# A change to a kernel

A Trainium2 kernel in Tile. Each change is traced through the code before it is run; then its result is given, and at the end why.

## The inputs

From the reference program:

~~~python
D_MODEL = 1024
BATCH = 1
SEQ = 512
DEPTH = 1
N_META = 16
RWKV_HEAD_DIM = 64
RWKV_HEADS = D_MODEL // RWKV_HEAD_DIM
RWKV_WIDTH = RWKV_HEADS * RWKV_HEAD_DIM
DECAY_LORA = 64
AAA_LORA = 64
GATE_LORA = 160
RWKV_LN_EPS = 64e-5
DIFF_HEAD_DIM = 64
DIFF_HEADS = D_MODEL // (2 * DIFF_HEAD_DIM)
DIFF_V_DIM = 2 * DIFF_HEAD_DIM
DIFF_QK_WIDTH = 2 * DIFF_HEADS * DIFF_HEAD_DIM
DIFF_V_WIDTH = DIFF_HEADS * DIFF_V_DIM
ROPE_THETA = 500000.0
ROPE_DIM = DIFF_HEAD_DIM // 4
D_FF = 4 * D_MODEL
N_BRANCH = 2
Q_BLOCK = 128
NORM_EPS = 1e-5
SUBLN_EPS = 1e-5
RWKV_COLS = 3 * RWKV_WIDTH + DECAY_LORA + AAA_LORA + GATE_LORA
DIFF_COLS = 2 * DIFF_QK_WIDTH + DIFF_V_WIDTH
GATE_COLS = N_BRANCH * D_MODEL
N_IN = RWKV_COLS + DIFF_COLS + GATE_COLS
kernel_name = "hybrid_rwkv7_diffattn_gated_block"
_first_inputs = setup_inputs
_narrow_inputs = setup_inputs
~~~

The reference program's inputs, by name, type and shape:

~~~text
x: float32 [1, 512, 1024]
meta_tokens: float32 [16, 1024]
norm_mix_w: float32 [1, 1024]
w_in: float32 [1, 1024, 8480]
rwkv_mu: float32 [1, 3360]
rwkv_w0: float32 [1, 1024]
rwkv_w2: float32 [1, 64, 1024]
rwkv_a0: float32 [1, 1024]
rwkv_a2: float32 [1, 64, 1024]
rwkv_g2: float32 [1, 160, 1024]
rwkv_k_k: float32 [1, 1024]
rwkv_k_a: float32 [1, 1024]
rwkv_r_k: float32 [1, 16, 64]
rwkv_ln_w: float32 [1, 1024]
rwkv_ln_b: float32 [1, 1024]
rwkv_w_o: float32 [1, 1024, 1024]
diff_lq1: float32 [1, 64]
diff_lk1: float32 [1, 64]
diff_lq2: float32 [1, 64]
diff_lk2: float32 [1, 64]
diff_subln_w: float32 [1, 128]
diff_w_o: float32 [1, 1024, 1024]
w_out: float32 [1, 1024, 1024]
norm_mlp_w: float32 [1, 1024]
mlp_w1: float32 [1, 1024, 4096]
mlp_w2: float32 [1, 4096, 1024]
final_norm_w: float32 [1024]
~~~

## The kernel

This version passes the check below. Parts that the changes do not touch are left out, as marked.

~~~python
import math
from contextlib import ExitStack, nullcontext
import numpy as np
import concourse.bass as bass
import concourse.tile as tile
from concourse import mybir
from concourse._compat import with_exitstack
F32 = mybir.dt.float32
F32R = mybir.dt.float32r
BF16 = mybir.dt.bfloat16
AF = mybir.ActivationFunctionType
ALU = mybir.AluOpType
AX = mybir.AxisListType
PSUM = bass.MemoryType.PSUM
DRAM = bass.MemoryType.DRAM
P = 128
# ... lines 17 to 22 left out
PT = 576
PH = PT // 2
OFF = PT - T
NC = 9
C = 64
DFF = 4 * D
C_W = 3072
C_Q = 3360
C_G = 6432
EXPC = math.exp(-0.5)
LAM0 = 0.8 - 0.6 * math.exp(-0.3 * 0)
NORM_EPS = 1e-5
ROOT = 32.0
GN_EPS = 64e-5
R_NM, R_MU, R_W0, R_A0, R_KK, R_KA, R_RK, R_LW, R_LB, R_NF, R_SUB = 0, 8, 35, 43, 51, 59, 67, 75, 83, 91, 99
NROW = 100
K_ID, K_MSK, K_BLK, K_RST, K_CAU, K_COS, K_SIN = 0, 128, 193, 321, 385, 513, 513 + 528
KN = K_SIN + 528
def constants():
    k = np.zeros((P, KN), np.float32)
    p = np.arange(P)
    k[:, K_ID:K_ID + P] = np.eye(P, dtype=np.float32)
    t = np.arange(C)
    k[:, K_MSK:K_MSK + C + 1] = (p % C)[:, None] < np.arange(C + 1)[None]
    k[:, K_BLK:K_BLK + P] = (p // C)[:, None] == (p // C)[None]
    k[:, K_CAU:K_CAU + P] = np.where(p[None] <= p[:, None], 0.0, -3.3895313892515355e38)
    k[:, K_RST:K_RST + C] = t != 0
    inv = np.float32(500000.0) ** (-np.arange(0, 16, 2, dtype=np.float32) / np.float32(16))
    ang = (np.arange(T, dtype=np.float32)[None] * inv.astype(np.float32)[:, None]).astype(np.float32)
    sgn = np.where((p % 16) < 8, -1.0, 1.0)[:, None]
# ... lines 53 to 59 stand in the diff
    nc = tc.nc
    const = ctx.enter_context(tc.tile_pool(name="const", bufs=1))
    dram = ctx.enter_context(tc.tile_pool(name="dram", bufs=1, space=DRAM))
    wtiles = {}
    def load_raw(w, k0, nk, c0, ncol, pool, tag, bufs):
        t = pool.tile([P, nk * ncol], F32, tag=tag, name=tag, bufs=bufs)
        v = t.rearrange("p (k c) -> p k c", k=nk)
        nc.sync.dma_start(out=v, in_=w[k0 * P:(k0 + nk) * P, c0:c0 + ncol].rearrange("(k p) c -> p k c", p=P))
        return v
    def weights(w, k0, nk, c0, ncol, how=None, lo_eng=None):
        pool, tag, per, nraw, nsp = how or wtiles["how"]
        out = []
        for k in range(0, nk, per):
            hi, lo = split(load_raw(w, k0 + k, per, c0, ncol, pool, tag + "raw", nraw), pool, tag, lo_eng, nsp)
            out += [(hi[:, i, :], lo[:, i, :]) for i in range(per)]
        return out
    def split(src, pool, tag, lo_eng=None, bufs=2):
        n = math.prod(src.shape[1:])
        hi, lo = (pool.tile([P, n], F32R, tag=tag + x, name=tag + x, bufs=bufs) for x in ("hi", "lo"))
        if len(src.shape) == 3:
            hi, lo = (x.rearrange("p (a b) -> p a b", b=src.shape[-1]) for x in (hi, lo))
        split_to(src, hi, lo, lo_eng)
        return hi, lo
    def split_to(src, hi, lo, lo_eng=None):
        nc.scalar.activation(out=hi, in_=src, func=AF.Copy)
        (lo_eng or nc.vector).tensor_tensor(out=lo, in0=src, in1=hi.bitcast(F32), op=ALU.subtract)
    def mm(o, l, r, start, stop):
        return nc.tensor.matmul(o, lhsT=l, rhs=r, start=start, stop=stop)
    def mm3(outs, l_hi, l_lo, r_hi, r_lo, start, stop):
        for ps, cs in outs:
            mm(ps, l_hi, r_hi[:, cs], start, False)
        for ps, cs in outs:
            mm(ps, l_hi, r_lo[:, cs], False, False)
        for ps, cs in outs:
# ... lines 94 to 97 left out
    for i in range(4):
        t = p0.tile([P, D], F32, tag="xt", name="xt", bufs=4)
        nc.sync.dma_start(out=t, in_=ins["x"][0, P * i:P * (i + 1), :])
        xt.append(t)
# ... lines 102 to 111 left out
    nc.scalar.activation(out=blk_r, in_=kt[:, 0:P], func=AF.Copy)
    blk = blk_r.bitcast(F32)
    rst = const.tile([P, PT], BF16, name='rst')
    nc.vector.tensor_copy(rst.rearrange('p (a b) -> p a b', b=C), kt[:, P:P + C].unsqueeze(1).to_broadcast((P, NC, C)))
# ... lines 116 to 137 left out
    with p0stack, tc.tile_pool(name="ps0", bufs=3, space=PSUM) as ps0:
        rows = p0.tile([P, P], F32, name="rows", bufs=1)
        nc.vector.memset(rows, 0.0)
        def row(r, n, ap):
            nc.sync.dma_start(out=rows[r:r + n, 0:ap.shape[-1]], in_=ap)
        def vec(name):
            a = ins[name]
            while len(a.shape) > 1 and name != "rwkv_r_k":
# ... lines 146 to 180 left out
        for j in range(NT):
            ps = tps[j] if j < 2 else turned(j)
            w = par[:, R_NM + j:R_NM + j + 1]
            for dst, src in ((slice(M, T), ps), (slice(0, M), pm[:, j, :])):
                nc.scalar.activation(out=h_hi[j][:, dst], in_=src, func=AF.Copy, scale=w)
# ... lines 186 to 193 left out
        nc.vector.tensor_reduce(out=l2, in_=lp, axis=AX.X, op=ALU.add)
        nc.scalar.activation(out=l2, in_=l2, func=AF.Exp)
        nc.vector.tensor_tensor(out=lam, in0=l2[:, 0:1], in1=l2[:, 1:2], op=ALU.subtract)
        nc.vector.tensor_scalar(out=lam, in0=lam, scalar1=LAM0, scalar2=None, op0=ALU.add)
    full = slice(0, S)
    HALVES = (slice(0, TH), slice(TH, T))
    w_in = ins["w_in"][0]
    od_d = dram.tile([P, NT, S], F32, name="od_d")
    or_d = dram.tile([P, NT, S], F32, name="or_d")
    with tc.using_default_side("right"):
        gpool = hstack.enter_context(tc.tile_pool(name="gpool", bufs=1))
        early = hstack.enter_context(tc.tile_pool(name="early", bufs=1))
    th_d = dram.tile([P, 2 * NT, S], F32, name="th_d")
    q_d = dram.tile([P, NT, S], F32, name="q_d")
    kv_d = [dram.tile([P, NT, T], F32, name=n) for n in ("k_d", "v_d")]
    with tc.tile_pool(name="pd", bufs=1) as pd_, tc.tile_pool(name="pe", bufs=1) as pe_, tc.tile_pool(name="pr", bufs=1) as pr_, tc.tile_pool(name="psg", bufs=2, space=PSUM) as psg, tc.tile_pool(name="psr", bufs=2, space=PSUM) as psr, tc.manual_schedule(engines={mybir.EngineType.PE}):
        def bank_r(tag, bufs):
            return (psg if tag == "gm" else psr).tile([P, S], F32, tag=tag, name=tag, bufs=bufs)
        def sm():
            return bank_r("sm", 1)
        def py():
            return bank_r("py", 1)
        def gm():
            return bank_r("gm", 2)
        dbanks = [0]
        def dense_bank():
            i = dbanks[0] % 4
            dbanks[0] += 1
            return psf.tile([P, S], F32, tag=f"fil{i}", name="fil") if i < 2 else psj.tile([P, S], F32, tag=f"pj{i}", name="pj")
        def cv(t):
# ... lines 224 to 237 stand in the diff
        wa_lo = early.tile([P, PT], F32R, name="wa_lo")
        g_hi, g_lo, g_end = (early.tile([P, S], F32R, name=n) for n in ("g_hi", "g_lo", "g_end"))
        w2z = pe_.tile([P, 2, P], F32R, name="w2z")
        nc.vector.tensor_scalar(out=w2z, in0=kc[:, 0:2 * P].rearrange("p (a b) -> p a b", a=2) if K_BLK >= 2 * P else par[:, 0:1].unsqueeze(2).to_broadcast((P, 2, P)), scalar1=0.0, scalar2=None, op0=ALU.mult)
        GS = {}
        projected, prepared, finished, inverted, chained = {}, {}, {}, {}, {}
        def shifted(pss, halves, dst, mc, m=P):
            o = T - dst.shape[-1]
            last = None
            for ps, cs in zip(pss, halves):
                n = cs.stop - cs.start
                sh = early.tile([P, TH + 1], F32, tag="sh", name="sh", bufs=2)
                if last is None:
                    nc.gpsimd.memset(sh[:m, 0:1], 0.0)
                else:
                    nc.gpsimd.tensor_copy(sh[:m, 0:1], last[:m, ln:ln + 1])
                last, ln = sh, n
                nc.scalar.activation(out=sh[:m, 1:n + 1], in_=ps[:m], func=AF.Copy, scale=par[:m, mc:mc + 1])
                a = max(o - cs.start, 0)
                nc.vector.scalar_tensor_tensor(out=dst[:, cs.start + a - o:cs.stop - o], in0=ps[:m, a:n], scalar=par2[:m, mc:mc + 1], in1=sh[:m, a:n], op0=ALU.mult, op1=ALU.add)
        LATE = (slice(M - 2, M + 254), slice(M + 254, T))
        def job_wa():
            def evac(pss):
                wa = early.tile([P, PT], F32, tag="ks", name="wa", bufs=2)
                nc.vector.memset(wa[:, 0:OFF], 0.0)
                shifted(pss, HALVES, wa[:, OFF:PT], R_MU + 24)
                nc.scalar.activation(out=wa[0:64, OFF:PT], in_=wa[0:64, OFF:PT], func=AF.Tanh)
                for i in range(2):
                    r = slice(64 * i, 64 * i + 64)
                    for q in range(2):
                        nc.scalar.activation(out=twice[i][64 * q:64 * q + 64, :], in_=wa[r, :], func=AF.Copy)
# ... lines 269 to 271 left out
        def job_g(i):
            m = (P, 32)[i]
            def evac(pss):
                assert 0 not in inverted and "s4" not in projected
                g = pe_.tile([P, 32, 32], F32, tag="s4", name="g", bufs=3).rearrange("p a b -> p (a b)")[:m, 0:S]
# ... lines 277 to 281 left out
                else:
                    for q in (0, 64):
                        nc.scalar.activation(out=g_end[q:q + 32, :], in_=g, func=AF.Copy)
# ... lines 285 to 287 left out
        def job_p(grp, which, pr):
            ct = 2 * grp + pr
            a = "rkv".index(which)
            def evac(pss):
# ... lines 292 to 298 left out
                projected[which, grp, pr] = (pe["t"] + 2.5, t)
            return a * D + P * ct, LATE if which == "r" else HALVES, evac
        def job_f(c0, cuts, dst, func, scale):
            def evac(pss):
                t = gpool.tile([P, T], F32, tag="th", name="th", bufs=2)
# ... lines 304 to 311 left out
        for grp in range(1, 4):
            need += [(w, grp, pr) for w, pr in (("k", 0), ("r", 0), ("k", 1), ("r", 1), ("v", 0), ("v", 1))]
        other = []
        real = (slice(M, T),)
        for h in range(NT):
            other.append((C_Q + P * h, real, q_d[:, h, :], AF.Copy, 0.125))
            for i in range(2):
                other.append((C_Q + D * (i + 1) + P * h, HALVES, kv_d[i][:, h, :], AF.Copy, 1.0))
        for m in range(2 * NT):
            other.append((C_G + P * m, real, th_d[:, m, :], AF.Tanh, 0.5))
        def allowed(n):
            if n[0] == "g" or n[1] == 0:
                return True
            if n[0] == "k":
                return (n[1] - 1, n[2]) in prepared
            return n[1] == 1 or n[1] - 2 in finished
        def jobs():
            yield job_wa()
            while need or other:
                if need and (allowed(need[0]) or not other):
                    if not allowed(need[0]):
                        yield None
                        continue
                    n = need.pop(0)
                    yield job_g(n[1]) if n[0] == "g" else job_p(n[1], n[0], n[2])
                else:
                    yield job_f(*other.pop(0))
        def wide():
            source = jobs()
            raws, splits = [], []
            over = False
            def more():
                while True:
                    job = next(source, "end")
                    if job == "end":
                        return
                    if job is None:
                        yield None
                        continue
                    box = []
                    for k in range(0, NT, 2):
                        yield job, box, k
# ... lines 354 to 367 stand in the diff
                    c, raw = raws.pop(0)
                    splits.append((c, split(raw, gpool, "w", nc.gpsimd, 4)))
                    load()
                if not splits:
                    if over:
                        return
                    yield None
                    continue
                ((c0, cuts, evac), box, k0), (hi, lo) = splits[0]
                if k0 == 0:
                    box += [dense_bank()[:, 0:cs.stop - cs.start] for cs in cuts]
                for l, r in ((hi, h_hi), (hi, h_lo), (lo, h_hi)):
                    for i in range(2):
                        k = k0 + i
                        for ps, cs in zip(box, cuts):
                            mm(ps, l[:, i, :], r[k][:, cs], k == 0 and l is hi and r is h_hi, k == NT - 1 and l is lo)
                            if not (i and l is lo and ps is box[-1]):
                                yield 0.00046 * ps.shape[-1]
                if k0 == NT - 2:
                    evac(box)
                splits.pop(0)
                yield 0.00046 * box[-1].shape[-1]
        def group(grp):
            G = {"n": grp}
# ... lines 392 to 398 stand in the diff
        def until(d, *keys):
            def at(k):
                v = d[k]
                return v[0] if isinstance(v, tuple) else v
            return lambda: all(k in d and at(k) <= pe["t"] for k in keys)
        def prepare(grp, pr, G):
            ct = 2 * grp + pr
            ctc = slice(P * ct, P * (ct + 1))
            yield until(projected, ("k", grp, pr))
            ks = projected["k", grp, pr][1]
            def col(r, t=par):
                return t[:, r + ct:r + ct + 1]
            def temp(name):
                return pr_.tile([P, 640], F32, tag="tt", name=name, bufs=2)
            kk = pd_.tile([P, PT], F32, tag="kk", name="kk", bufs=1)
            nc.scalar.activation(out=kk, in_=ks, func=AF.Copy, scale=col(R_KK))
            sq = temp("sq")[:, 0:PT]
            nc.scalar.activation(out=sq, in_=kk, func=AF.Square)
            raw = pr_.tile([P, 2, P], F32, tag="raw", name="raw")
            for i, name in enumerate(("rwkv_w2", "rwkv_a2")):
                for q in (0, 64):
                    nc.sync.dma_start(out=raw[q:q + 64, i, :], in_=ins[name][0, :, ctc])
            w2 = pe_.tile([P, 2, P], F32R, tag="w2", name="w2")
            nc.scalar.activation(out=w2, in_=raw, func=AF.Copy)
            for i in range(2):
                r = slice(64 - 64 * i, 128 - 64 * i)
                nc.scalar.activation(out=w2z[64 * i:64 * i + 64, i, :], in_=raw[64 * i:64 * i + 64, i, :], func=AF.Copy)
                nc.vector.tensor_tensor(out=w2[r, i, :], in0=raw[r, i, :], in1=w2[r, i, :].bitcast(F32), op=ALU.subtract)
            yield 2.2
            ps = gm()
# ... lines 429 to 431 left out
            nrm = pe_.tile([P, 5, 2], F32, tag="nrm", name="nrm", bufs=2)
            nc.vector.tensor_scalar(out=nrm, in0=ps[:, 0:10].rearrange("p (a b) -> p a b", b=2), scalar1=1e-24, scalar2=None, op0=ALU.max)
            nc.gpsimd.tensor_tensor(out=nrm, in0=nrm, in1=halfs[:, 0:10].rearrange("p (a b) -> p a b", b=2), op=ALU.pow)
            def low_rank(a, dst, bias):
                for i in range(2):
                    ps = gm()[:, 0:PH]
# ... lines 438 to 443 left out
            if grp == 0 and pr == 0:
                yield until(projected, "wa")
            ld = pd_.tile([P, PT], F32, tag="ld", name="ld", bufs=1)
            yield from low_rank(0, ld, col(R_W0, par2))
# ... lines 448 to 451 left out
            nc.scalar.activation(out=nrb, in_=nrm.unsqueeze(3).to_broadcast((P, 5, 2, C)), func=AF.Copy, scale=-1.0)
            E = pd_.tile([P, NC, C + 1], F32, tag="E", name="E")
# ... lines 454 to 456 left out
            nc.gpsimd.tensor_copy(G["eC"][:, pr, :], E[:, :, C])
            yield 3.5
            pk = gm()
            for b in range(4):
                turn_over(pk[:, P * b:P * (b + 1)], nrb[:, b, :, :], ident)
            nc.vector.tensor_tensor(out=kk[:, 0:S], in0=pk, in1=kk[:, 0:S], op=ALU.mult)
            pk = gm()
            turn_over(pk[:, 0:C], nrb[64:128, 4, :, :], ident[64:128, 64:128])
            nc.vector.tensor_tensor(out=kk[:, S:PT], in0=pk[:, 0:C], in1=kk[:, S:PT], op=ALU.mult)
            yield 0.6
            BK = pe_.tile([P, NC, 2, C], F32, tag="BK", name="BK", bufs=1)
            av = temp("av")[:, 0:PT]
            yield from low_rank(1, av, col(R_A0, par2))
            t = temp("t")[:, 0:PT]
            nc.scalar.activation(out=t, in_=av, func=AF.Identity, scale=col(R_KA, par2), bias=col(R_KK, par2))
            nc.vector.tensor_tensor(out=BK[:, :, 1, :], in0=cv(t), in1=cv(ks), op=ALU.mult)
            nc.scalar.activation(out=av, in_=av, func=AF.Identity, scale=-0.5, bias=halfs[:, 0:1])
            nc.vector.tensor_tensor(out=BK[:, :, 0, :], in0=cv(av), in1=cv(kk), op=ALU.mult)
            prepared[grp, pr] = True
            return BK, kk, ld, E
        def masked(out, ps, m, n):
            nc.vector.tensor_tensor(out=out, in0=ps, in1=m.unsqueeze(1).to_broadcast((out.shape[0], n, m.shape[-1])), op=ALU.mult)
        def products(grp, pr, G, BK, kk, ld, E):
            ct = 2 * grp + pr
            ND, N21 = G["ND"], G["N21"]
            yield until(projected, ("r", grp, pr))
            kkv, ei, rs = cv(kk), cv(ld), projected["r", grp, pr][1]
            AR, GR, KB = G["AR"], G["GR"], G["KB"]
            for r, q in ((slice(0, 64), 0), (slice(64, 128), 2)):
                nc.vector.tensor_tensor(out=AR[r, :, pr, q, :], in0=kkv[r], in1=E[r, :, 0:C], op=ALU.mult)
            nc.vector.tensor_tensor(out=AR[:, 1:NC, pr, 1, :], in0=cv(rs), in1=E[:, 1:NC, 1:C + 1], op=ALU.mult)
            nc.vector.scalar_tensor_tensor(out=cv(rs), in0=cv(rs), scalar=par[:, R_RK + ct:R_RK + ct + 1], in1=BK[:, 1:NC, 1, :], op0=ALU.mult, op1=ALU.mult)
            nc.vector.tensor_tensor(out=BK, in0=BK, in1=ei.unsqueeze(2).to_broadcast((P, NC, 2, C)), op=ALU.mult)
            De = pr_.tile([P, 640], F32, tag="tt", name="De", bufs=2)[:, 0:S].rearrange("p (c k) -> p c k", k=C)
# ... lines 491 to 497 stand in the diff
                rk = slice(64 - 64 * h, 128 - 64 * h)
                ra, rb = slice(64 * h, 64 * h + 32), slice(64 * h + 32, 64 * h + 64)
                for c0 in (1, 5):
                    cs = slice(c0, c0 + 4)
                    ps = gm().rearrange("p (c b t) -> p c b t", c=4, b=2)
                    for c in range(4):
                        ms(ps[:, c, :, :], BK[r, c0 + c, :, :], AR[r, c0 + c, pr, h:h + 2, :], True, True)
                    nc.scalar.activation(out=ND[ra, cs, pr, :], in_=ps[b0, :, h, 0:32], func=AF.Copy)
                    nc.scalar.activation(out=ND[rb, cs, pr, :], in_=ps[b1, :, h, 32:64], func=AF.Copy)
                    nc.scalar.activation(out=N21[ra, cs, pr, :], in_=ps[b0, :, h, 32:64], func=AF.Copy)
                    masked(AR[rk, cs, pr, 2 * h, :], ps[64:128, :, h, :], m_str[64:128], 4)
                    masked(GR[:, c0 - 1:c0 + 3, pr, h, :], ps[:, :, 1 - h, :], m_inc, 4)
                    yield 0.8
                p0 = gm()[:, 0:C]
                ms(p0, BK[r, 0, :, :], AR[r, 0, pr, 2 * h, :], True, True)
                nc.scalar.activation(out=ND[ra, 0, pr, :], in_=p0[b0, 0:32], func=AF.Copy)
                nc.scalar.activation(out=ND[rb, 0, pr, :], in_=p0[b1, 32:64], func=AF.Copy)
                nc.scalar.activation(out=N21[ra, 0, pr, :], in_=p0[b0, 32:64], func=AF.Copy)
                nc.vector.tensor_tensor(out=AR[rk, 0, pr, 2 * h, :], in0=p0[64:128], in1=m_str[64:128], op=ALU.mult)
                yield 0.6
            if pr == 1:
                G["products"] = True
            for h in range(2):
                r = slice(64 * h, 64 * h + 64)
                ps = gm()
                for c in range(NC - 1):
                    ms(ps[:, C * c:C * (c + 1)], BK[r, c, :, :], De[r, c, :], True, True)
                nc.scalar.activation(out=KB[:, h, pr, :, :], in_=cv(ps), func=AF.Copy)
                yield 0.8
        NU = 2 * NC
        def substitution(G):
            projected["s4"] = True
# ... lines 530 to 537 stand in the diff
                m, w = 31 - j, j + 1
                tv = tmp[:, 0:m * w].rearrange("p (a b) -> p a b", a=m)
                nc.vector.tensor_tensor(out=tv, in0=Dm[:, j + 1:32, j:j + 1].to_broadcast((P, m, w)), in1=Tm[:, j:j + 1, 0:w].to_broadcast((P, m, w)), op=ALU.mult)
                nc.vector.tensor_tensor(out=Tm[:, j + 1:32, 0:w], in0=Tm[:, j + 1:32, 0:w], in1=tv, op=ALU.add)
                yield 0.8
            T1 = G["T1"] = pe_.tile([P, 32, 32], F32, tag="s4", name="T1", bufs=3)
# ... lines 544 to 550 stand in the diff
            T1, Td = G["T1"], G["Td"]
# ... lines 552 to 560 stand in the diff
                for h in range(2):
                    r = slice(64 * h, 64 * h + 32)
                    r2 = slice(64 * h + 32, 64 * h + 64)
                    for u in range(u0, u0 + 6):
                        ms(ps[r2, 32 * (u - u0):32 * (u - u0) + 32], N2u[r, u, :], T1[r, u, :], True, True)
                pb = pbs[u0] = pe_.tile([P, 192], F32, tag="pb", name="pb", bufs=2)
                nc.scalar.activation(out=pb[32:64], in_=ps[32:64], func=AF.Copy)
                nc.vector.tensor_copy(pb[96:128], ps[96:128])
            def second(u0):
                ps = gm()[:, 0:192]
                pb = pbs[u0]
                for h in range(2):
                    r = slice(64 * h, 64 * h + 32)
                    r2 = slice(64 * h + 32, 64 * h + 64)
                    for u in range(u0, u0 + 6):
                        ms(ps[r, 32 * (u - u0):32 * (u - u0) + 32], pb[r2, 32 * (u - u0):32 * (u - u0) + 32], TT[r2, u, 32:64], True, True)
                pv = ps.rearrange("p (u t) -> p u t", t=32)
                nc.scalar.activation(out=TT[0:32, u0:u0 + 6, 32:64], in_=pv[0:32], func=AF.Copy)
                nc.vector.tensor_copy(TT[64:96, u0:u0 + 6, 32:64], pv[64:96])
            for f, u0 in ((first, 0), (first, 6), (second, 0), (first, 12), (second, 6), (second, 12)):
                f(u0)
                yield 0.8
            inverted[G["n"]] = pe["t"] + 1.0
        def chain(G):
            AR, GR, KB, TT, eC = (G[x] for x in ("AR", "GR", "KB", "TT", "eC"))
            Yg = G["Yg"] = pr_.tile([P, 2, NC - 1, C], F32, tag="Yg", name="Yg")
            vs = [projected["v", G["n"], pr][1] for pr in range(2)]
            def rd(ps):
                return ps[:, 0:2 * C].rearrange("p (r d) -> p r d", r=2)
            def values(c, n):
                pv = py()
# ... lines 592 to 594 left out
                for i in range(n):
                    t = pr_.tile([P, 2, 2, 2, C], F32, tag="suv", name="suv", bufs=3)
                    pvv = pv[C * i:C * (i + 1), 0:256].rearrange("p (r h d) -> p h r d", r=2, h=2)
                    for h in range(2):
                        nc.scalar.activation(out=t[64 - 64 * h:128 - 64 * h, 0, h], in_=pvv[:, h], func=AF.Copy)
                    nc.scalar.activation(out=t[64:128, 1], in_=pvv, func=AF.Copy)
                    ts.append(t)
# ... lines 602 to 609 left out
            for c in range(NC):
                suv = nxt
                px = sm()
# ... lines 613 to 616 left out
                with tc.high_priority(HURRY):
                    nc.scalar.activation(out=x1, in_=rd(px), func=AF.Copy)
                yield 0.9
                pu = sm()
                for pr in range(2):
                    for h in range(2):
                        r = slice(64 * h, 64 * h + 64)
                        ms(pu[r, C * pr:C * (pr + 1)], TT[r, 2 * c + pr, :], x1[r, pr, :], True, True)
                with tc.high_priority(HURRY):
                    nc.scalar.activation(out=suv[0:64, 1, 0], in_=rd(pu)[0:64], func=AF.Copy)
                    nc.vector.tensor_copy(suv[0:64, 1, 1], rd(pu)[64:128])
                yield 1.1
                if c < NC - 1:
                    nxt = todo.pop(0)
                    pS = sm()
# ... lines 632 to 634 left out
                    with tc.high_priority(HURRY):
                        if c == 0:
                            nc.vector.tensor_copy(nxt[0:64, 0, 0], rd(pS)[0:64])
                            nc.scalar.activation(out=nxt[64:128, 0, 1], in_=rd(pS)[64:128], func=AF.Copy)
# ... lines 639 to 641 left out
                    if c < NC - 2:
# ... lines 643 to 646 left out
                if c > 0:
                    ps = py()
                    for pr in range(2):
                        o = slice(C * pr, C * (pr + 1))
                        for h, r in enumerate(rows):
                            ms(ps[r, o], AR[r, c, pr, 1, :], suv[r, 0, h, pr, :], True, False)
                        for h, r in enumerate(rows):
                            ms(ps[r, o], GR[:, c - 1, pr, h, :], suv[:, 1, h, pr, :], False, True)
                    nc.scalar.activation(out=Yg[:, :, c - 1, :], in_=rd(ps), func=AF.Copy)
                yield 1.2
                if c % 2 and c + 2 < NC:
                    todo += values(c + 2, 2)
            chained[G["n"]] = pe["t"]
        def finish(grp, G):
            Yg = G["Yg"]
            yv = Yg.rearrange("p r c d -> p (r c) d")
            var = pr_.tile([P, 16], F32, tag="var", name="var")
            rsh, vs = ([projected[w, grp, pr][1] for pr in range(2)] for w in "rv")
            def norm(i, n):
                for j in range(0, n, 8):
                    o = 8 * i + j
                    ysq = pr_.tile([P, 640], F32, tag="tt", name="ysq", bufs=2)[:, 0:S].rearrange("p (a b) -> p a b", b=C)
                    nc.scalar.activation(out=ysq, in_=yv[:, o:o + 8, :], func=AF.Square)
                    nc.vector.tensor_reduce(out=var[:, o:o + 8], in_=ysq, axis=AX.X, op=ALU.add)
                v = var[:, 8 * i:8 * i + n]
                nc.vector.tensor_scalar(out=v, in0=v, scalar1=1.0 / C, scalar2=GN_EPS, op0=ALU.mult, op1=ALU.add)
                nc.gpsimd.tensor_tensor(out=v, in0=v, in1=halfs[:, 0:n], op=ALU.pow)
            def scaled(i, n):
                y = yv[:, 8 * i:8 * i + n, :]
                nc.vector.tensor_tensor(out=y, in0=y, in1=var[:, 8 * i:8 * i + n].unsqueeze(2).to_broadcast((P, n, C)), op=ALU.mult)
            def bonus(pr):
                r = rsh[pr]
                hi = pr_.tile([P, 640], F32R, tag="tt", name="bhi", bufs=2)[:, 0:S]
                nc.scalar.activation(out=hi, in_=r, func=AF.Copy)
# ... lines 681 to 687 stand in the diff
            def gate_weights(pr):
                ct = 2 * grp + pr
                g2 = ins["rwkv_g2"][0, :, P * ct:P * (ct + 1)]
                raw = pr_.tile([P, 2, P], F32, tag="raw", name="raw")
                nc.sync.dma_start(out=raw[:, 0, :], in_=g2[0:P, :])
                for q in range(4):
                    nc.sync.dma_start(out=raw[32 * q:32 * q + 32, 1, :], in_=g2[P:160, :])
                g2h = pr_.tile([P, 2, P], F32R, tag="g2h", name="g2h")
                g2l = pr_.tile([P, P], F32R, tag="g2l", name="g2l")
                nc.scalar.activation(out=g2h, in_=raw, func=AF.Copy)
                nc.vector.tensor_tensor(out=g2l, in0=raw[:, 0, :], in1=g2h[:, 0, :].bitcast(F32), op=ALU.subtract)
                nc.vector.tensor_tensor(out=g2h[64:96, 1, :], in0=raw[64:96, 1, :], in1=g2h[64:96, 1, :].bitcast(F32), op=ALU.subtract)
                return g2h, g2l
            gw = gate_weights(0)
            norm(0, 8)
            norm(1, 8)
            for pr in range(2):
                yield from bonus(pr)
            for pr in range(2):
                scaled(pr, 8)
# ... lines 708 to 714 stand in the diff
                yf = pr_.tile([P, 640], F32, tag="tt", name="yf", bufs=2)[:, 0:S]
                nc.scalar.activation(out=yf, in_=ps, func=AF.Identity, scale=par[:, R_LW + ct:R_LW + ct + 1], bias=par[:, R_LB + ct:R_LB + ct + 1])
                nc.vector.tensor_tensor(out=yf, in0=yf, in1=rsh[pr], op=ALU.add)
                g2h, g2l = gw or gate_weights(pr)
# ... lines 719 to 765 stand in the diff
                    s[1] = w if callable(w) else pe["t"] + w
                moved = True
                break
            if moved:
                continue
            got = next(stream, "end") if stream else None
            if got == "end":
                stream = None
            elif got is None:
                pe["t"] += 0.1
# ... lines 776 to 782 stand in the diff
    def weighed(name):
        act = []
        for k in range(NT):
            t = po.tile([P, S], F32, tag="ol", name="ol", bufs=2)
            nc.sync.dma_start(out=t, in_=or_d[:, k, :])
            hi, lo = (po.tile([P, S], F32R, tag=f"o{x}{k}", name=f"o{x}{k}") for x in "hl")
            split_to(t, hi, lo, nc.gpsimd)
            act.append((hi, lo))
        for m in range(NT):
            ps = fil()
            for k, (whi, wlo) in enumerate(weights(ins[name][0], 0, NT, P * m, P, SMALL, nc.gpsimd)):
                mm3([(ps, full)], whi, wlo, *act[k], k == 0, k == NT - 1)
            th = po.tile([P, S], F32, tag="oth", name="oth", bufs=2)
            nc.sync.dma_start(out=th, in_=th_d[:, m, :])
            nc.vector.scalar_tensor_tensor(out=th, in0=th, scalar=1.0, in1=ps, op0=ALU.add, op1=ALU.mult)
            nc.sync.dma_start(out=th_d[:, m, :], in_=th)
    with tc.tile_pool(name="wpool", bufs=2) as wpool, tc.tile_pool(name="pa1", bufs=1, reuse_waits="tile") as pa1, tc.tile_pool(name="pa2", bufs=1, reuse_waits="tile") as pa2, tc.tile_pool(name="pa", bufs=2, reuse_waits="tile") as pa, tc.tile_pool(name="psa", bufs=2, space=PSUM, reuse_waits="tile") as psa, ExitStack() as ostack:
        with tc.using_default_side("right"):
            po = ostack.enter_context(tc.tile_pool(name="po", bufs=1, reuse_waits="tile"))
        def bank_a(tag, bufs, shape=(P, S)):
            return psa.tile(list(shape), F32, tag=tag, name=tag, bufs=bufs)
        SMALL = (wpool, "w", 4, 2, 2)
        ka = pa1.tile([P, KN - K_CAU], F32, name="ka", bufs=1)
        nc.sync.dma_start(out=ka, in_=ins["consts"][:, K_CAU:KN])
        ones = pa.tile([P, 1], F32, name="ones", bufs=1)
        nc.vector.memset(ones, 1.0)
        rope = ka[:, K_COS - K_CAU:KN - K_CAU].rearrange("p (a t) -> p a t", a=2)
        cau = pa.tile([P, P], BF16, name="cau", bufs=1)
        nc.vector.tensor_copy(cau, ka[:, 0:P])
        idb = pa.tile([P, P], BF16, name="idb", bufs=1)
        nc.vector.tensor_copy(idb, ident)
        def heads(hp):
# ... lines 815 to 819 left out
            for a in range(2):
                for h in range(2):
# ... lines 822 to 830 left out
                    qk.append(x)
# ... lines 832 to 840 left out
            for h in range(2):
# ... lines 842 to 845 left out
                pv = bank_a("sm", 2, (P, 4, P))
# ... lines 847 to 849 left out
                pv = bank_a("sm", 2, (M, P))
                nc.tensor.transpose(out=pv, in_=vf[:, 0:M], identity=ident)
                vm = vms[(2 * hp + h) % 4]
                for q in (0, 64):
                    nc.scalar.activation(out=vm[q:q + M], in_=pv, func=AF.Copy)
                nc.vector.tensor_tensor(out=vm[32:32 + M], in0=pv, in1=vm[0:M].bitcast(F32), op=ALU.subtract)
                vs.append((vh, vl, vm))
            return [(qs[h], qs[2 + h], vs[h]) for h in range(2)]
        UP, DOWN = slice(0, 64), slice(64, 128)
        def queries(x):
            out = []
            for s, (r, o) in enumerate(((UP, DOWN), (DOWN, UP))):
                t = pa1.tile([P, S], F32R, tag=f"q{s}", name=f"q{s}", bufs=4)
                nc.scalar.activation(out=t[r], in_=x[r, M:T], func=AF.Copy)
                nc.gpsimd.tensor_tensor(out=t[o], in0=x[r, M:T], in1=t[r].bitcast(F32), op=ALU.subtract)
                out.append(t)
            return out
        def keys(x):
            lo = pa2.tile([P, T], F32R, tag="klo", name="klo", bufs=3)
            out = []
            for s, (r, o) in enumerate(((UP, DOWN), (DOWN, UP))):
                t = pa2.tile([P, T], F32R, tag=f"k{s}", name=f"k{s}", bufs=4)
                nc.scalar.activation(out=t[r], in_=x[r], func=AF.Copy)
                nc.vector.tensor_copy(t[o], t[r].bitcast(F32))
                nc.vector.tensor_tensor(out=lo[r], in0=x[r], in1=t[r].bitcast(F32), op=ALU.subtract)
                out.append(t)
# ... lines 876 to 881 left out
        def softmax(q, k, i, s):
# ... lines 883 to 888 left out
            for n, (c0, c1) in enumerate(cuts):
# ... lines 890 to 895 left out
                scs.append((sc, c0, c1))
# ... lines 897 to 903 left out
        def attend(q, k, v, before):
# ... lines 905 to 907 left out
            for half in range(2):
# ... lines 909 to 911 left out
                for i in (2 * half, 2 * half + 1):
# ... lines 913 to 919 left out
                    att.append((pa0, i))
# ... lines 921 to 925 left out
                for b in range(half + 1):
                    tr = bank_a("sm", 2)
# ... lines 928 to 934 left out
                trm = bank_a("sm", 2, (M, 256))
# ... lines 936 to 939 left out
                for z in (0, 32):
                    nc.scalar.activation(out=am[z:z + M], in_=trm, func=AF.Copy)
# ... lines 942 to 950 left out
            of = pa.tile([P, S], F32, tag="of", name="of", bufs=2)
            nc.scalar.activation(out=of, in_=ops, func=AF.Copy)
            return of, r0
        def head_scale(of, r0):
            osq = pa.tile([P, S], F32, tag="osq", name="osq", bufs=1)
            nc.scalar.activation(out=osq, in_=of, func=AF.Square)
            pn = bank_a("sm", 2)
# ... lines 958 to 966 left out
            nc.scalar.activation(out=rb, in_=rn.unsqueeze(2).to_broadcast((P, 4, P)), func=AF.Copy)
            return rb
        def head_norm(hd, of, rb):
            pn = bank_a("sm", 2)
# ... lines 971 to 976 left out
        for t in vms + [am]:
            nc.vector.tensor_scalar(out=t, in0=ka[:, K_COS - K_CAU:K_COS - K_CAU + t.shape[-1]], scalar1=0.0, scalar2=None, op0=ALU.mult)
# ... lines 979 to 996 left out
    slots = [0, 0]
    def slot(name="x", right=False):
# ... lines 999 to 1022 left out
    for half in range(2):
        acc = [bank() for _ in range(4)]
        for k in range(NT):
            if k % 2 == 0:
                raw = load_raw(ins["diff_w_o"][0], k, 2, 512 * half, 512, wc, "wraw", 2)
            whi, wlo = slot("xw", True), slot("xw", True)
            split_to(raw[:, k % 2, :], whi, wlo)
            if half == 0:
                od.append(branch(od_d[:, k, :]))
# ... lines 1032 to 1034 left out
        for i in range(4):
# ... lines 1036 to 1040 left out
            nc.scalar.activation(out=hi, in_=th, func=AF.Copy, scale=0.5)
            nc.vector.scalar_tensor_tensor(out=lo, in0=th, scalar=0.5, in1=hi.bitcast(F32), op0=ALU.mult, op1=ALU.subtract)
            mg.append((hi, lo))
    wtiles["how"] = (wc2, "w", 8, 3, 2)
    with tc.using_default_side("right"):
        pd = ctx.enter_context(tc.tile_pool(name="pd2", bufs=1))
    res = []
    for i in range(4):
        t = pd.tile([P, D], F32, tag=f"res{i}", name=f"res{i}")
        nc.sync.dma_start(out=t, in_=ins["x"][0, P * i:P * (i + 1), :])
        res.append(t)
# ... lines 1052 to 1073 left out
    def final(i):
        rs = scale_of(1, i)
        for c in range(2):
            cs = slice(512 * c, 512 * (c + 1))
            y = ys[i][:, cs]
            if c:
                nc.scalar.activation(out=y, in_=y, func=AF.Copy, scale=rs)
# ... lines 1081 to 1105 left out
    for i in range(4):
# ... lines 1107 to 1109 left out
        hn.append(t)
    h2 = []
    for j in range(NT):
        ps = bank()
# ... lines 1114 to 1117 left out
        nc.scalar.activation(out=hi, in_=ps, func=AF.Copy, scale=w)
        nc.vector.scalar_tensor_tensor(out=lo, in0=ps, scalar=w, in1=hi.bitcast(F32), op0=ALU.mult, op1=ALU.subtract)
        h2.append((hi, lo))
# ... lines 1121 to 1123 left out
    for half in range(2):
        hid = []
        for m in range(16):
# ... lines 1127 to 1133 left out
            hid.append((hi, lo))
        moving(ins["mlp_w2"][0], 16 * half, 16, hid, add_res_sum(1) if half else add_res, half == 1)
_INS = ["x", "meta_tokens", "norm_mix_w", "w_in", "rwkv_mu", "rwkv_w0", "rwkv_w2", "rwkv_a0", "rwkv_a2", "rwkv_g2",
        "rwkv_k_k", "rwkv_k_a", "rwkv_r_k", "rwkv_ln_w", "rwkv_ln_b", "rwkv_w_o", "diff_lq1", "diff_lk1", "diff_lq2",
        "diff_lk2", "diff_subln_w", "diff_w_o", "w_out", "norm_mlp_w", "mlp_w1", "mlp_w2", "final_norm_w"]
def kernel(**inputs):
    import concourse.bacc as _bacc
    import concourse.tile as _tile
    from concourse.bass_utils import run_bass_kernel_spmd as _run
# ... lines 1143 to 1146 left out
    for name, a in host.items():
        arrays[f"in_{name}_dram"] = a
        aps[name] = nc.dram_tensor(f"in_{name}_dram", a.shape, mybir.dt.from_np(a.dtype), kind="ExternalInput").ap()
# ... lines 1150 to 1154 left out
~~~

## The check

Each version is built for the chip and then run in the instruction-level simulator with its race detector on. The run must end, and the outputs must be finite and agree with the reference within bounds. A version can fail by a data race, a semaphore race, a deadlock, NaN or inf, wrong values, a read of memory that it has not written, or a refusal by the build. The simulator fills memory that was never written with NaN and refuses most reads of bytes that still belong to an earlier tile. Tile gives a tile its slot at its first write; tiles of one tag take their slots in the order in which the code first writes them, while other ready work may be reordered; a deadlock over slots is found when the kernel is built.

## Change 1, to the kernel above

~~~diff
--- before.py
+++ after.py
@@ -53,7 +53,8 @@
     k[:, K_COS:K_COS + T] = np.cos(ang.astype(np.float64))[p % 8]
     k[:, K_SIN:K_SIN + T] = np.sin(ang.astype(np.float64))[p % 8] * sgn
     return k
-DEBT = 1.0
+DEBT = 0.6
+RATIO = 1.2
 HURRY = 400
 @with_exitstack
 def hybrid_layer(ctx: ExitStack, tc: tile.TileContext, ins, out):
@@ -224,14 +225,17 @@
             return t.rearrange("p (c t) -> p c t", t=C)
         pe = {"t": 0.0, "debt": 0.0}
         def ms(o, l, r, start, stop):
-            n = math.prod(o.shape[1:]) * (0.00046 if l.dtype == F32R else 0.00085 if o.shape[0] <= 64 else 0.0017)
+            n = math.prod(o.shape[1:])
+            n = n * 0.00046 if l.dtype == F32R else max(n, 64) * 0.0008 if o.shape[0] <= 64 else 0.112 if l.shape[0] <= 64 else max(n, 64) * 0.0017
             pe["t"] += n
             pe["debt"] += n
             return mm(o, l, r, start, stop)
         def turn_over(o, i, idn):
-            pe["t"] += 0.22
-            pe["debt"] += 0.22
+            pe["t"] += 0.11
+            pe["debt"] += 0.11
             nc.tensor.transpose(out=o, in_=i, identity=idn)
+        def pinned(i):
+            tc.keep_in_program_order(i)
         cen = pr_.tile([P, P], F32, name="cen")
         nc.vector.scalar_tensor_tensor(out=cen, in0=blk, scalar=-1.0 / C, in1=ident, op0=ALU.mult, op1=ALU.add)
         twice = [early.tile([P, PT], F32R, name=n) for n in ("w_hi", "a_hi")]
@@ -354,14 +358,14 @@
             chunks = more()
             def load():
                 nonlocal over
-                while len(raws) < 4 and not over:
+                while len(raws) < 3 and not over:
                     c = next(chunks, "end")
                     if c == "end":
                         over = True
                     elif c is None:
                         return
                     else:
-                        raws.append((c, load_raw(w_in, c[2], 2, c[0][0], P, gpool, "wraw", 4)))
+                        raws.append((c, load_raw(w_in, c[2], 2, c[0][0], P, gpool, "wraw", 3)))
             while True:
                 load()
                 while raws and len(splits) < 4:
@@ -392,7 +396,7 @@
             for name, shape in (("AR", (NC, 2, 3, C)), ("GR", (NC - 1, 2, 2, C)), ("KB", (2, 2, NC - 1, C))):
                 G[name] = (pr_ if grp % 2 else pd_).tile([P] + list(shape), F32, tag=name, name=name)
             G["ND"] = pe_.tile([P, 16, 2, 32], F32, tag="ND", name="ND")
-            G["N21"] = pe_.tile([P, NC, 2, 32], F32, tag="N21", name="N21", bufs=1)
+            G["N21"] = pe_.tile([P, NC, 2, 32], F32, tag="N21", name="N21", bufs=2)
             G["eC"] = pr_.tile([P, 2, NC], F32, tag="eC", name="eC", bufs=2)
             nc.gpsimd.memset(G["ND"][:, NC:16, :, :], 0.0)
             return G
@@ -491,7 +495,7 @@
             for h in range(2):
                 r = slice(64 * h, 64 * h + 64)
                 nc.gpsimd.tensor_tensor(out=De[r], in0=ident[r, r].unsqueeze(1).to_broadcast((C, NC - 1, C)), in1=G["eC"][r, pr, 0:NC - 1].unsqueeze(2).to_broadcast((C, NC - 1, C)), op=ALU.mult)
-            yield 8.0
+            yield 10.0
             b0, b1 = slice(0, 32), slice(32, 64)
             for h in range(2):
                 r = slice(64 * h, 64 * h + 64)
@@ -530,8 +534,8 @@
             NDu = G["ND"].rearrange("p c r t -> p (c r) t")
             Dm, Tm = (pe_.tile([P, 32, 32], F32, tag="s4", name=x, bufs=3) for x in ("Dm", "Tm"))
             tmp = pe_.tile([P, 256], F32, tag="tmp", name="tmp")
-            nc.gpsimd.memset(Tm, 0.0)
-            nc.gpsimd.memset(Tm.rearrange("p a b -> p (a b)")[:, 0:1024:33], 1.0)
+            pinned(nc.gpsimd.memset(Tm, 0.0))
+            pinned(nc.gpsimd.memset(Tm.rearrange("p a b -> p (a b)")[:, 0:1024:33], 1.0))
             nc.vector.transpose(out=Dm, in_=NDu.rearrange("p u t -> p t u"))
             yield 3.0
             for j in range(31):
@@ -544,7 +548,10 @@
             nc.vector.transpose(out=T1.rearrange("p u s -> p s u"), in_=Tm.rearrange("p t s -> p s t"))
             Td = G["Td"] = pe_.tile([P, 32, 32], F32, tag="s4", name="Td", bufs=3)
             nc.vector.transpose(out=Td.rearrange("p u t -> p t u"), in_=Tm)
-            G["substituted"] = pe["t"] + 6.0
+            yield 5.0
+            if G["n"]:
+                yield until(chained, G["n"] - 1)
+            yield from inverse(G)
         def inverse(G):
             TT = G["TT"] = pr_.tile([P, NU, C], F32, tag="TT", name="TT")
             N2u = G["N21"].rearrange("p c r t -> p (c r) t")
@@ -552,9 +559,9 @@
             for q in (1, 3, 0, 2):
                 r = slice(32 * q, 32 * q + 32)
                 o = 32 * (q % 2)
-                nc.scalar.activation(out=TT[r, :, o:o + 32], in_=Td[r, 0:NU, :], func=AF.Copy)
+                pinned(nc.scalar.activation(out=TT[r, :, o:o + 32], in_=Td[r, 0:NU, :], func=AF.Copy))
                 if q % 2:
-                    nc.gpsimd.memset(TT[r, :, 0:32], 0.0)
+                    pinned(nc.gpsimd.memset(TT[r, :, 0:32], 0.0))
             pbs = {}
             def first(u0):
                 ps = gm()[:, 0:192]
@@ -681,7 +688,7 @@
                 lo = pr_.tile([P, 640], F32R, tag="tt", name="blo", bufs=2)[:, 0:S]
                 nc.vector.tensor_tensor(out=lo, in0=r, in1=hi.bitcast(F32), op=ALU.subtract)
                 yield 2.0
-                ps = py()
+                ps = gm()
                 ms(ps, blk_r, hi, True, False)
                 ms(ps, blk_r, lo, False, True)
                 nc.vector.tensor_tensor(out=r, in0=ps, in1=vs[pr][:, C:PT], op=ALU.mult)
@@ -708,7 +715,7 @@
             yield 1.5
             for pr in range(2):
                 ct = 2 * grp + pr
-                ps = sm()
+                ps = gm()
                 for c in range(NC - 1):
                     for r in (slice(0, 64), slice(64, 128)):
                         ms(ps[r, C * c:C * (c + 1)], Yg[r, pr, c, :], ident[r, r], True, True)
@@ -719,47 +726,50 @@
                 if not gw:
                     yield 3.0
                 gw = None
-                ps = py()
+                ps = gm()
                 for l, r in ((g2h[:, 0, :], g_hi), (g2h[:, 0, :], g_lo), (g2l, g_hi)):
                     ms(ps, l, r, l is not g2l and r is g_hi, False)
                 ms(ps, g2h[0:96, 1, :], g_end[0:96, :], False, True)
                 nc.vector.tensor_tensor(out=yf, in0=ps, in1=yf, op=ALU.mult)
                 nc.sync.dma_start(out=or_d[:, ct, :], in_=yf)
                 yield 1.0
-            finished[grp] = True
+            finished[grp] = pe["t"]
         def states():
             for grp in range(4):
                 yield until(inverted, grp)
                 yield until(projected, ("v", grp, 0), ("v", grp, 1))
+                if grp:
+                    yield until(finished, grp - 1)
                 yield from chain(GS[grp])
         def operands():
-            for grp in range(4):
+            for grp in range(6):
                 if grp > 1:
                     yield until(chained, grp - 2)
-                G = GS[grp] = group(grp)
-                for pr in range(2):
-                    yield from products(grp, pr, G, *(yield from prepare(grp, pr, G)))
-                strands.append([substitution(G), 0.0])
-                if grp:
-                    yield until(chained, grp - 1)
                     yield 0.8
-                    yield from finish(grp - 1, GS[grp - 1])
-                yield until(G, "substituted")
-                yield from inverse(G)
-            yield until(chained, 3)
-            yield 0.8
-            yield from finish(3, GS[3])
+                    yield from finish(grp - 2, GS[grp - 2])
+                if grp < 4:
+                    G = GS[grp] = group(grp)
+                    for pr in range(2):
+                        yield from products(grp, pr, G, *(yield from prepare(grp, pr, G)))
+                    if grp:
+                        yield until(inverted, grp - 1)
+                    strands.append([substitution(G), 0.0])
+                    yield 0.1
         strands = [[states(), 0.0], [operands(), 0.0]]
         stream = wide()
         while strands or stream:
             moved = False
-            for s in sorted(strands, key=lambda s: strands.index(s) != len(strands) - 1 or len(strands) < 3):
+            for s in sorted(strands, key=lambda s: ("substitution", "states", "operands").index(s[0].gi_code.co_name)):
                 w = s[1]
                 if not (w() if callable(w) else w <= pe["t"]):
                     continue
                 if pe["debt"] > DEBT and stream and s[0].gi_code.co_name != "substitution":
                     continue
+                t = pe["t"]
                 w = next(s[0], None)
+                if pe["t"] > t:
+                    pe["t"] += 0.2
+                    pe["debt"] += 0.2
                 if w is None:
                     strands.remove(s)
                 else:
@@ -776,7 +786,7 @@
                 pe["debt"] = 0.0
             else:
                 pe["t"] += got
-                pe["debt"] = max(pe["debt"] - 1.2 * got, 0.0)
+                pe["debt"] = max(pe["debt"] - got / RATIO, 0.0)
             assert pe["t"] < 5000
     hstack.close()
     pstack.close()
~~~

### Trace

**1. The diff, hunk by hunk.**
- Constants: `DEBT = 0.6`, new `RATIO = 1.2`. They touch trace-time pacing only.
- `ms`, `turn_over`: new cost formulas. `pinned(i)` calls `tc.keep_in_program_order(i)`.
- `wide.load`: at most 3 entries in `raws`; tag "wraw" bufs 4→3.
- `group`: "N21" bufs 1→2 in `pe_`.
- `products`: `yield 8.0`→`10.0`.
- `substitution`: two pinned gpsimd memsets. Its tail yields, waits for `chained[n-1]`, then runs `inverse(G)`.
- `inverse`: pinned TT writes.
- `bonus`, `finish`: three banks move from `py`/`sm` to `gm` (tag "gm", bufs 2). `finished[grp] = pe["t"]`.
- `states` waits for `finished[grp-1]`; `operands` runs six trips with finish two groups behind; the strand sort is new; a step that uses PE adds 0.2; debt repayment becomes `got / RATIO`.

**2. New names.** `RATIO` is module level. `inverse` is defined after `substitution` in the same function, but the generator runs only when stepped, by which time the name is bound. `G["n"]` comes from `G = {"n": grp}`. The sort key needs `co_name` in the tuple: the strands are `states()`, `operands()` and `substitution(G)`; `yield from inverse(G)` leaves the outer generator's code object in place. `index` therefore finds each one. In `ms`, `l.shape` and `l.dtype` exist on every operand passed. `keep_in_program_order` is a builder method whose definition is not printed; nothing shown contradicts it. `pinned` takes the return value of memset and activation, as `mm` returns that of matmul.

**3. Can the strands wait on each other for ever?**
- Trip 0: group 0, products 0, append substitution 0.
- Trip 1: group 1, prepare and products 1, `until(inverted, 0)`. Substitution 0 has n = 0, so it skips the chained wait and reaches `inverted[0]`. Substitution 1 is appended.
- `states` runs chain 0 after `inverted[0]` and the v projections; `chained[0]` is set.
- Trip 2: `until(chained, 0)`, finish 0, group 2, products 2, `until(inverted, 1)`. Substitution 1 needs `chained[0]`, already met. Chain 1 needs `inverted[1]` and `finished[0]`, both reachable.
- Trip 3: `chained[1]`, finish 1, group 3, products 3, `inverted[2]` (needs `chained[1]`), append substitution 3.
- Trips 4 and 5: finish 2 after `chained[2]`, finish 3 after `chained[3]`; chain 3 needs `finished[2]`, set in trip 4.

No cycle. `until` compares `at(k) <= pe["t"]`, so storing a float in `finished` gives the intended time test.

**4. Do the projections still arrive?** `allowed` for r and v of group 2 needs `0 in finished`, set at the head of trip 2, before products 2 asks for r. For group 3 it needs `1 in finished`, at the head of trip 3. For k it needs `(n-1, pr) in prepared`, which precedes. While `need[0]` is barred, `other` or `None` is served, and `None` adds 0.1 to the clock. When the stream ends, `got` is `None` and the clock still moves. This closes.

**5. ND has one slot: does group 1's memset come before the reader of ND 0?** After `strands.append([substitution(G), 0.0])`, operands yields 0.1. The loop breaks and sorts again with substitution first; its w is 0.0 and the debt test exempts it. Its first step emits the memsets and `nc.vector.transpose(out=Dm, in_=NDu...)` before operands can resume to call `group(1)`. The same holds for substitutions 1 and 2. Every ND reader is traced before the next ND writer.

**6. N21.** `inverse(0)` may read N21 0 while products 1 writes N21 1: two live tiles, two slots. N21 2 is first written in products 2, after `chained[0]`, which follows `inverted[0]`. With one slot products 1 would have had a live predecessor; the added slot covers this.

**7. AR, GR, KB, eC, TT, Yg.** Even groups use `pd_`, odd `pr_`, one slot each. Group 2's writes follow `chained[0]`, group 3's follow `chained[1]`; finish does not read them. eC has two slots and the same bound. TT has one slot in `pr_`: TT 1 is first written in `inverse(1)`, after `until(chained, 0)`. Yg has one slot: Yg 1 is first written in chain 1, and `yield until(finished, grp - 1)` puts every Yg 0 read ahead of it.

**8. The "s4" tag, three slots, four tiles per group.** Tm, Dm and T1 take three; Td is written after the last read of Dm in the 31-trip loop, so Dm's slot can free. Tm 1 is written after `inverted[0]`, so the readers of T1 0 and Td 0 are already traced. `tmp` follows the same order.

The g tile shares the tag and asserts `"s4" not in projected`. The head of the `need` list is left out. The added 0.2 and the slower repayment give the dense stream more work before substitution 0 starts, which likely moves the g jobs earlier, not later.

**9. "gm", two slots, is now used by two strands at once.** Is one held across a yield while the other rotates? In `inverse`, `first` and `second` allocate, multiply and evacuate before the yield. In products, each `ps` or `p0` is evacuated before its yield. In prepare, the two `pk` banks are each read before the next is taken. In finish, the transpose bank is read by `yf`'s activation before `if not gw: yield 3.0`, and the gate bank by the multiply before `yield 1.0`. In `bonus` the product reads it at once. Lines 429–431 and 438–443 are left out; even one bank held there leaves a second slot for `inverse`, whose banks free themselves. Shapes are all within [P, S], one bank.

Every matmul group is closed within its own bank before release, so no other strand's start clears the written bits of an open group.

**10. "tt", "raw", "g2h", "var".** All belong to the operands strand. Finish 0 is traced wholly before prepare 2, so hi and lo in `bonus` are the only two live "tt" tiles across `yield 2.0`. The g2h of pr 0 is read by its matmuls before `gate_weights(1)` is traced. `sm` and `py` are now chain's alone.

**11. wraw.** `load` stops at three. A pop is followed at once by `split`, which traces both reads before the next `load`. At most three live; three slots.

**12. Data in TT after pinning.** q = 1, 3 write columns 32:64 and zero 0:32 of rows 32–63 and 96–127; q = 0, 2 write columns 0:32 of the other rows; `second` writes their 32:64. `chain` reads after `inverted`. All bytes are written. The old tiles' readers are traced before the next tile's first write (steps 5 to 8), so likely no cycle forms on ACT or Pool. Pool touches only SBUF here, as the Trainium skill's PSUM page requires.

**13. Space.** N21 adds 9·2·32·4 = 2304 B per partition; wraw gives back 1024 B. Net +1280 B. The pools' total cannot be formed from the printed lines.

**14. Weighing.** No fault was found. The riskiest new access is ND's reuse by `group(grp + 1)` while substitution runs beside it, closed by the 0.1 yield after the append, together with the sort that places substitution first and the debt test that exempts it. Next is TT, closed by `yield until(chained, G["n"] - 1)`. Residual doubt lies in SBUF space, the s4 assertion and slot pressure in left-out lines. The forecast is a pass.

Verdict before the run: it passes the check (chance of passing: 77 in 100).

### Result

The version passed the check. It also gave the right result on a Trainium2 chip.

## Why change 1 passed

A near version deadlocked:

~~~text
DeadlockException: Deadlock detected!
Tile ND_1575 (needed by I-1578, InstMemset from kernel.py::401) is waiting for a slot of tag 'ND' (without tag= or offset=, a tile's tag is its name) of pool 'pe' (bufs=1); all of that tag's slots are held by ND_306.
Tile vs_4518 (needed by I-4519, InstMemset from kernel.py::300) is waiting for a slot of tag 'vs' (without tag= or offset=, a tile's tag is its name) of pool 'early' (bufs=4); all of that tag's slots are held by vs_1213, vs_1314, vs_1932, vs_2098.
[cut]
~~~

From that version to this one:

~~~diff
--- before.py
+++ after.py
@@ -755,4 +755,5 @@
                         yield until(inverted, grp - 1)
                     strands.append([substitution(G), 0.0])
+                    yield 0.1
         strands = [[states(), 0.0], [operands(), 0.0]]
         stream = wide()
~~~

`ND` has one slot, and two strands touch it. `group(grp)` first writes the next `ND` with `nc.gpsimd.memset(G["ND"][:, NC:16, :, :], 0.0)`; `substitution` reads the old one through `NDu` in its transpose into `Dm`. The slot frees only after the old tile's last reader, so that reader must not come to wait behind the next tile's first write; in this kernel tracing the reader first ensures this. The stated slot model lets other ready work be reordered, so a later trace alone need not block it. Here the transpose's `Dm` follows `Tm` in tag "s4", and the memsets of `Tm` are pinned on the engine that also runs the `ND` memset, which probably closes the cycle; the pinning method's definition is not printed.

After `strands.append([substitution(G), 0.0])` nothing else makes `operands` stop on trip 0: trip 1 has neither `until(chained, ...)` nor `finish`. `yield 0.1` returns control; the new sort puts `substitution` first, its wait is 0.0 and the debt test exempts it, so its first step traces the transpose before `group(1)` runs. On later trips `yield until(chained, grp - 2)` would stop `operands` anyway.

The near version lacks only that yield. Its message has `ND_1575` waiting on a memset while `ND_306` holds the sole slot: likely group 1's memset against group 0's tile, whose reader was not yet traced. The `vs` wait is probably a consequence; the rest is cut. The kernel before the change was protected by `yield until(G, "substituted")` ahead of the next `group`.

The trace in hindsight. Step 5 decided it: it names the 0.1 yield, the re-sort, the 0.0 wait and the exemption, then concludes that `ND`'s readers precede its next writer. The near version's deadlock fits that.

Recounted: 9·2·32·4 = 2304 B for `N21`, 1024 B back from "wraw", net 1280 B; three banks moved to `gm`; 31 loop trips; six `operands` trips.

Step 8's claim that the g jobs move earlier was a guess, with the head of `need` left out. Step 9 rested on left-out lines in `prepare` and `low_rank`, step 2 on an unprinted builder method. The pass settles the space doubt, the assertion and the slot pressure for this build; the chip run gave the right result too.

To carry over. When a generator appends a consumer strand and goes on to produce the next tile of a one-slot tag, check that it yields, and that the scheduler picks the consumer first, before the next tile's first write is traced. Check the first trip separately, since waits that guard later trips may be absent there.
